# A change to a kernel

A Trainium2 kernel in Tile. Each change is traced through the code before it is run; then its result is given, and at the end why.

## The inputs

From the reference program:

~~~python
D_MODEL = 2048
BATCH = 1
SEQ = 256
DEPTH = 2
HEAD_DIM = 64
N_MIX_HEADS = D_MODEL // HEAD_DIM
A_HEADS = N_MIX_HEADS // 4
A_KV_HEADS = A_HEADS // 4
B_HEADS = N_MIX_HEADS // 4
C_HEADS = N_MIX_HEADS - A_HEADS - B_HEADS
C_KV_HEADS = C_HEADS // 4
A_W = A_HEADS * HEAD_DIM
A_KV_W = A_KV_HEADS * HEAD_DIM
B_W = B_HEADS * HEAD_DIM
C_W = C_HEADS * HEAD_DIM
C_KV_W = C_KV_HEADS * HEAD_DIM
MIX_WIDTH = A_W + B_W + C_W
IN_SIZES = [A_W, A_KV_W, A_KV_W, B_W, B_W, B_W, C_W, C_KV_W, C_KV_W]
IN_WIDTH = sum(IN_SIZES)
IN_SPLITS = [int(v) for v in np.cumsum(IN_SIZES)[:-1]]
WINDOW = 128
A_BLOCK = 128
T5_BUCKETS = 32
T5_MAX_DIST = 128
GRID_W = 64
NA_ROWS_MAX = 8
NA_COLS = 16
NA_QCOLS = 16
C_BLOCK = 128
ROPE_THETA = 10000.0
D_FF = 4 * D_MODEL
EPS = 1e-6
MASK_VALUE = -1e30
kernel_name = "hymba_style_hybrid_encoder"
_drawn_inputs = setup_inputs
def setup_inputs(seed: int = 0) -> dict:
    key = jax.random.key(seed)
    ks = jax.random.split(key, 16)
    f32 = jnp.float32
    def nrm(k, shape, scale):
        return jax.random.normal(k, shape, f32) * scale
    return {
        "x": nrm(ks[0], (BATCH, SEQ, D_MODEL), 1.0),
        "norm_mix": 1.0 + nrm(ks[1], (DEPTH, D_MODEL), 0.02),
        "w_in": nrm(ks[2], (DEPTH, D_MODEL, IN_WIDTH), D_MODEL ** -0.5),
        "a_sink": nrm(ks[3], (DEPTH, A_HEADS), 0.5),
        "t5_table": nrm(ks[4], (T5_BUCKETS, A_HEADS), 0.5),
        "b_rpb": nrm(ks[5], (DEPTH, B_HEADS, 2 * NA_ROWS_MAX - 1, 2 * NA_COLS - 1), 0.5),
        "c_q_gain": 1.0 + nrm(ks[6], (DEPTH, HEAD_DIM), 0.02),
        "c_k_gain": 1.0 + nrm(ks[7], (DEPTH, HEAD_DIM), 0.02),
        "out_gain_a": 1.0 + nrm(ks[8], (DEPTH, A_W), 0.02),
        "out_gain_b": 1.0 + nrm(ks[9], (DEPTH, B_W), 0.02),
        "out_gain_c": 1.0 + nrm(ks[10], (DEPTH, C_W), 0.02),
        "w_o": nrm(ks[11], (DEPTH, MIX_WIDTH, D_MODEL), MIX_WIDTH ** -0.5),
        "norm_mlp": 1.0 + nrm(ks[12], (DEPTH, D_MODEL), 0.02),
        "w_up": nrm(ks[13], (DEPTH, D_MODEL, D_FF), D_MODEL ** -0.5),
        "w_down": nrm(ks[14], (DEPTH, D_FF, D_MODEL), D_FF ** -0.5),
        "norm_final": 1.0 + nrm(ks[15], (D_MODEL,), 0.02),
    }
def setup_inputs(seed=0):
    import zlib
    import numpy as np
    out = dict(_drawn_inputs(seed))
    spreads = {}
    factors = {'a_sink': 8.0,
     'c_q_gain': 5.568,
     'c_k_gain': 5.201,
     'out_gain_a': 6.288,
     'out_gain_b': 6.2,
     'out_gain_c': 4.218,
     'norm_mlp': 3.061,
     'norm_final': 2.754}
    for name, (base, spread) in spreads.items():
        noise = np.random.default_rng([zlib.crc32(name.encode()), seed]).standard_normal(out[name].shape)
        drawn = base * np.exp(spread * noise) if base else spread * noise
        out[name] = __import__('jax').numpy.asarray(drawn.astype(out[name].dtype))
    for name, factor in factors.items():
        out[name] = (out[name] * factor).astype(out[name].dtype)
    return out
~~~

## The kernel

This version passes the check below. Parts that the changes do not touch are left out, as marked.

~~~python
from collections import deque
from contextlib import ExitStack, nullcontext
import numpy as np
import concourse.bass as bass
import concourse.tile as tile
from concourse import mybir
from concourse._compat import with_exitstack
from concourse.masks import make_identity
F32 = mybir.dt.float32
F32R = mybir.dt.float32r
AF = mybir.ActivationFunctionType
ALU = mybir.AluOpType
AX = mybir.AxisListType
P = 128
D = 2048
L = 2
NT = 2
DFF = 8192
EPS = 1e-6
NEG = -1e30
NKB = D // P
IN_CHUNKS = ("qa", "kva", "kvc", "qc0", "qc1", "vb", "b0", "b1")
OUT_ORDER = "ACB"
GROUP_BLOCKS = {"A": (0, 1), "B": (2, 3), "C": (4, 5, 6, 7)}
def f(ap):
    return ap.bitcast(F32)
@with_exitstack
def tile_trunk(ctx: ExitStack, tc: tile.TileContext, x_in, w_in, w_o, w_up, w_down,
               gains, rowp, t5, rpb, gfin, cst, onehot, out):
    nc = tc.nc
    LOOK_LOAD, LOOK_SPLIT, LOOK_PREP, BUDGET = 7, 2, 5, 2.2
    N_WARM = 6
    D_X, D_S, D_SS, D_T, D_PV, D_QK, D_RQ, D_RK, D_SQ, D_R = 6.0, 6.0, 7.0, 18.0, 6.0, 6.0, 24.0, 16.0, 6.0, 4.0
    cp = ctx.enter_context(tc.tile_pool(name="cp", bufs=1))
    wp = ctx.enter_context(tc.tile_pool(name="wp", bufs=1))
    dp = ctx.enter_context(tc.tile_pool(name="dp", bufs=1))
    sp = ctx.enter_context(tc.tile_pool(name="sp", bufs=1))
    pp = ctx.enter_context(tc.tile_pool(name="pp", bufs=1, space=bass.MemoryType.PSUM))
    drp = ctx.enter_context(tc.tile_pool(name="drp", bufs=1, space=bass.MemoryType.DRAM))
    uid = [0]
    def nm(s):
        uid[0] += 1
        return f"{s}_{uid[0]}"
    def big(dt, *shape):
        return dp.tile([P, *shape], dt, tag="big", bufs=24, name=nm("big"))
    def mid(dt, *shape):
        return dp.tile([P, *shape], dt, tag="mid", bufs=6, name=nm("mid"))
    def side(*shape):
        return sp.tile([P, 1024], F32, tag="side", bufs=4, name=nm("side"))
    def spare(dt, h):
        return wp.tile([P, 2, 512], dt, tag=f"spare{h}", bufs=1, name=nm("spare"))
    def small(n):
        return sp.tile([P, n], F32, tag="small", bufs=24, name=nm("sm"))
    def mm_bank():
        return pp.tile([P, 512], F32, tag="bank", bufs=6, name=nm("mm"))
    def tr_bank():
        return pp.tile([P, 512], F32, tag="bank", bufs=6, name=nm("tr"))
    def score_banks():
        return pp.tile([P, 4, 256], F32, tag="S", bufs=1, name=nm("S"))
    ident = cp.tile([P, P], F32, name="ident")
    make_identity(nc, ident)
    gn = cp.tile([P, L, 3, NKB], F32, name="gn")
    x = cp.tile([P, NT, D], F32, name="x")
    cs = cp.tile([P, 320], F32, name="cs")
# ... lines 65 to 67 left out
    rp = cp.tile([P, L, 136], F32, name="rp")
    full = cp.tile([P, P], F32, name="full")
    nc.vector.memset(full, 1.0)
    rrow = cp.tile([P, 256], F32, name="rrow")
    mhalf = cp.tile([P, 16], F32, name="mhalf")
    nc.vector.memset(mhalf, -0.5)
    zero1 = cp.tile([P, 1], F32, name="zero1")
    nc.vector.memset(zero1, 0.0)
    negsink = cp.tile([P, L, 8], F32, name="negsink")
    avec = drp.tile([8, 512], F32, name="avec")
    ctab, stab = {}, {}
    def load_x(c0, c1):
        nc.sync.dma_start(x[:, :, c0:c1], x_in[:, c0:c1].rearrange("(t p) d -> p t d", p=P))
    def setup_loads():
        nc.sync.dma_start(cs, cst)
        nc.sync.dma_start(rp, rowp.rearrange("p (l k) -> p l k", l=L))
    def setup_tables():
        nc.vector.tensor_scalar(negsink, rp[:, :, 0:8], -1.0, None, op0=ALU.mult)
        for l in range(L):
            nc.vector.tensor_scalar(rp[:, l, 8:72], rp[:, l, 8:72], 0.125, None, op0=ALU.mult)
            for which, off in (("q", 8), ("k", 72)):
                g = rp[:, l:l + 1, off:off + 64]
                c = cp.tile([P, NT, 64], F32, name=f"ctab_{which}{l}")
                s = cp.tile([P, NT, 64], F32, name=f"stab_{which}{l}")
# ... lines 92 to 97 left out
    def setup_avec():
        t5x = cp.tile([33, 8], F32, name="t5x")
        nc.vector.memset(t5x[32:33, :], NEG)
        nc.sync.dma_start(t5x[0:32, :], t5)
        oh = dp.tile([33, 512], F32, tag="mid", bufs=6, name="oh")
        nc.sync.dma_start(oh, onehot)
        avs = dp.tile([8, 512], F32, tag="mid", bufs=6, name="avs")
        def mm():
            avp = tr_bank()
            nc.tensor.matmul(avp[0:8, :], t5x, oh, start=True, stop=True)
            nc.vector.tensor_copy(avs, avp[0:8, :])
            nc.sync.dma_start(avec, avs)
        add(mm, cost=0.9, delay=15.0)
# ... lines 111 to 115 left out
    def pinned():
        es = ExitStack()
        if hook[0]:
            for ins in (last_pe[0], last_act[0]):
                if ins is not None:
                    es.enter_context(tc.issue_after(ins))
        return es
    class Piece:
        pass
    def add(fn, cost, after=(), delay=0, front=False):
        p = Piece()
        p.fn, p.cost, p.after, p.delay, p.at, p.done = fn, cost, after, delay, cur[0], None
        bgq.insert(0 if front else len(bgq), p)
        return p
    def emit(p):
        bgq.remove(p)
        cur[0] += p.cost
        p.done = cur[0]
        p.fn()
    def tick():
        cur[0] += 2.6
        spent = 0.0
        for p in list(bgq):
            if spent and spent + p.cost > BUDGET:
                break
            if any(q.done is None for q in p.after):
                continue
            t0 = max([q.done + d for q, d in zip(p.after, p.delay)]) if p.after else p.at + p.delay
            if t0 <= cur[0]:
                emit(p)
                spent += p.cost
    def need(flag):
        while flag not in flags:
            emit(bgq[0])
    def halves(rows):
        return rows.rearrange("p k (s c) -> p s k c", s=2)
    def hprep(key, gcol, j, hT, ss, done, fin_rs, queue=True):
        def sq(t):
            junk = mid(F32, 512)
            last_sq[0] = nc.scalar.activation(junk, x[:, t, j * 512:(j + 1) * 512], AF.Square, bias=zero1[:, 0:1],
                                              accum_out=ss[:, t * 4 + j:t * 4 + j + 1]).ins
            if (j, t) == (3, 1):
                fin_rs()
        def half(h):
            ps = tr_bank()
            psv = ps.rearrange("p (k t c) -> p k t c", k=2, t=NT)
# ... lines 162 to 177 left out
        def p(h):
            half(h)
            flags.add((done, 2 * j + h))
        def p1():
            p(1)
            sq(0)
            sq(1)
# ... lines 185 to 187 left out
        add(p1, 0.45, after=(a,), delay=(0,))
    def mean_eps(ss, n_in, scale):
        tot = small(2)
        nc.vector.tensor_reduce(tot, ss.rearrange("p (t j) -> p t j", t=2), axis=AX.X, op=ALU.add)
        ms = small(2)
        nc.vector.tensor_scalar(ms, tot, scale, EPS, op0=ALU.mult, op1=ALU.add)
        return ms
    def rsqrt(ms, n):
        r = small(n)
        nc.gpsimd.tensor_tensor(r, ms, mhalf[:, 0:n], op=ALU.pow)
        return r
    def q_transposes(src, pr0, qT):
        ps = tr_bank()
        psv = ps.rearrange("p (k t c) -> p k t c", k=2, t=NT)
# ... lines 202 to 205 left out
        for par in range(2):
            lo, hi = 64 * par, 64 * par + 64
            nc.scalar.copy(qT[0:64, par::2, :], psr[lo:hi, :, :])
        for par in range(2):
            lo, hi = 64 * par, 64 * par + 64
            nc.vector.tensor_sub(qT[64:128, par::2, :], psr[lo:hi, :, :], f(qT[0:64, par::2, :]))
    def k_transposes(src, pr0, npr, kh, kl):
        ps = tr_bank()
        psv = ps.rearrange("p (k t c) -> p k t c", k=2, t=NT)
# ... lines 215 to 220 left out
        for rows, z, par in parts:
            nc.scalar.copy(kh[rows, par::2, :], z)
        for rows, z, par in parts:
            nc.vector.tensor_sub(kl[rows, par::2, :], z, f(kh[rows, par::2, :]))
    def v_split(ps, parts, t, r):
        src = [ps[:, c0:c0 + nh * 64].rearrange("p (h d) -> p h d", h=nh) for c0, nh, _ in parts]
        for s, (_, _, V) in zip(src, parts):
            nc.scalar.activation(V[:, t, :, 0, :], s, AF.Copy, scale=r)
        for s, (_, _, V) in zip(src, parts):
            nc.vector.scalar_tensor_tensor(V[:, t, :, 1, :], s, r, f(V[:, t, :, 0, :]),
                                           op0=ALU.mult, op1=ALU.subtract)
    def rope(raw, H, which, l, outs):
# ... lines 233 to 245 left out
        t2 = big(F32, NT, H, 64)
# ... lines 247 to 258 left out
        r = sp.tile([P, n], F32, tag="rq", bufs=3, name=nm("rq"))
# ... lines 260 to 264 left out
    def queue_unit(u, *preps):
        after = list(preps) + last_s[-1:]
        sc = add(lambda: unit_scores(u), 0.87, after=after, delay=[D_S] * len(preps) + [D_SS])
        tr = add(lambda: unit_transp(u), 0.87, after=(sc,), delay=(D_T,))
        add(lambda: unit_pv(u), 0.87, after=(tr,), delay=(D_PV,))
        last_s.append(sc)
    def unit_scores(u):
        S = score_banks()
# ... lines 273 to 310 left out
    def unit_transp(u):
        u.ph = big(F32R, 2, 512)
        u.pl = big(F32R, 2, 512)
        for kb in range(2):
            ps = tr_bank()
            for s in range(4):
                c = u.col(s)
                nc.tensor.transpose(ps[:, c * P:(c + 1) * P], u.p[:, s, kb * P:(kb + 1) * P], ident)
            nc.scalar.copy(u.ph[:, kb, :], ps)
            nc.vector.tensor_sub(u.pl[:, kb, :], ps, f(u.ph[:, kb, :]))
    def unit_pv(u):
# ... lines 322 to 337 left out
        ot = dp.tile([64, 512], F32, tag="mid", bufs=6, name=nm("ot"))
        nc.scalar.copy(ot, ps[64:128, :])
        raw = u.raw()
        for par in range(2):
# ... lines 342 to 351 left out
    def mix_prep(l, grp, blk, raw, mixT, sqacc, done):
        m = big(F32R, 2, 2, 256)
        mixT[blk] = m
        for kk in range(2):
# ... lines 356 to 362 left out
        if first:
            acc = sp.tile([P, 256], F32, tag="sqacc", bufs=3, name=nm("sqacc"))
# ... lines 365 to 370 left out
        if blk == GROUP_BLOCKS[grp][-1]:
            add(lambda: mix_rs(l, grp, acc, done), 0.45, delay=D_SQ)
            flags.add(("mix", l, grp))
    def mix_rs(l, grp, acc, done):
        ps = tr_bank()
        for t in range(NT):
            nc.tensor.matmul(ps[:, t * 64:(t + 1) * 64], acc[:, t * P:(t + 1) * P], full[:, 0:64], start=True, stop=True)
        ms = small(2)
        nc.vector.tensor_scalar(ms, ps[:, 0:128].rearrange("p (t c) -> p t c", t=2)[:, :, 0],
                                1.0 / (256 * len(GROUP_BLOCKS[grp])), EPS, op0=ALU.mult, op1=ALU.add)
        done["r" + grp] = rsqrt(ms, 2)
        flags.add(("mixr", l, grp))
    steps = []
    class Step:
        def __init__(self, src, kk, n, pre, mm, fourth=True, loads=None, prep=None, raw=None, post=None):
            self.src, self.kk, self.n, self.pre, self.mm, self.fourth = src, kk, n, pre, mm, fourth
            self.loads, self.prep, self.raw, self.post = loads or [], prep, raw, post
    def mode_b(banks, h_tile, wh, wl, sub, first, last, n=512, blocks=(0, 1), lo_last=False):
        def one(t, i, part):
            kk = sub[i]
            a = h_tile[i][:, int(part == "lh"), kk, t * P:(t + 1) * P]
            return nc.tensor.matmul(banks[t][:, 0:n], a, (wl if part == "hl" else wh)[:, i, :],
                                    start=first and i == 0 and part == "hh",
                                    stop=last and i == len(sub) - 1 and part == stop).ins
        if hook[0]:
            stop = "hl"
            for part in ("hh", "lh", "hl"):
                with pinned():
                    ins = [one(t, i, part) for t in blocks for i in range(len(sub))]
                last_pe[0] = ins[-1]
                if part == "hh":
                    hook[0]()
            return
        if lo_last:
            stop = "hl"
            for part in ("hh", "lh", "hl"):
                for t in blocks:
                    for i in range(len(sub)):
                        one(t, i, part)
            return
        stop = "lh"
        for t in blocks:
            for i in range(len(sub)):
                for part in ("hh", "hl", "lh"):
                    one(t, i, part)
    state = {}
    def layer_steps(l):
        st = {"hT": [None] * 8, "ss": small(8), "mixT": [None] * 8, "sqacc": {}, "rg": {}, "V": {}, "q": {}, "k": {}}
        state[l] = st
        def rs_mix():
            st["r"] = rsqrt(mean_eps(st["ss"], 4, 1.0 / D), 2)
        def mlp_rs():
            r = rsqrt(mean_eps(st["ss2"], 4, 1.0 / D), 2)
            def rows():
                dg = mid(F32, 2, P)
                for t in range(NT):
                    nc.vector.tensor_scalar(dg[:, t, :], ident, r[:, t:t + 1], None, op0=ALU.mult)
                ps = tr_bank()
                for t in range(NT):
                    nc.tensor.matmul(ps[:, t * P:(t + 1) * P], full, dg[:, t, :], start=True, stop=True)
                nc.vector.tensor_copy(rrow, ps[:, 0:256])
                flags.add(("rrow", l))
            add(rows, 0.45, delay=D_R, front=True)
        st["rs_mix"] = rs_mix
        def proj_evac(name, banks):
# ... lines 436 to 446 left out
            elif name == "vb":
                V = [big(F32R, NT, 4, 2, 64) for _ in range(2)]
# ... lines 449 to 451 left out
            elif name == "kvc":
                raw = mid(F32, NT, 4, 64)
                V = big(F32R, NT, 4, 2, 64)
# ... lines 455 to 460 left out
                def outs(t, a, b):
                    nc.gpsimd.tensor_add(ks[:, t, :].rearrange("p (h d) -> p h d", h=4), a, b)
# ... lines 463 to 466 left out
            elif name in ("qc0", "qc1"):
# ... lines 468 to 472 left out
                def outs(t, a, b):
                    nc.gpsimd.tensor_add(qs[:, t, :].rearrange("p (h d) -> p h d", h=8), a, b)
# ... lines 475 to 477 left out
                for g in range(2):
                    qT = big(F32R, 4, 256)
                    pq = add(lambda g=g, qT=qT: q_transposes(qs, 2 * g, qT), 0.45, delay=D_RQ)
                    for qb in range(2):
                        c0 = qb * 8 + 4 * g
                        queue_unit(g_unit(l, st, "C", 2 * i + g, qb, qT, kh, kl, st["V"]["C"],
                                          rq=rq[:, c0:c0 + 4]), pq, st["kC"])
            elif name == "qa":
                qs = big(F32, NT, 512)
                for t in range(NT):
                    nc.scalar.activation(qs[:, t, :], banks[t], AF.Copy, scale=r[:, t:t + 1])
                st["q"]["A"], st["qA"] = [], []
                for g in range(2):
                    qT = big(F32R, 4, 256)
                    st["q"]["A"].append(qT)
                    st["qA"].append(add(lambda g=g, qT=qT: q_transposes(qs, 2 * g, qT), 0.45, delay=D_QK))
            else:
                ks = mid(F32, NT, P)
                V = mid(F32R, NT, 2, 2, 64)
                for t in range(NT):
                    nc.scalar.activation(ks[:, t, :], banks[t][:, 0:P], AF.Copy, scale=r[:, t:t + 1])
                    v_split(banks[t], [(128, 2, V)], t, r[:, t:t + 1])
                kh, kl = mid(F32R, 2, 256), mid(F32R, 2, 256)
                pk = add(lambda: k_transposes(ks, 0, 1, kh, kl), 0.3, delay=D_QK)
                for g in range(2):
                    bias = bias_a(g)
# ... lines 504 to 506 left out
        for name in IN_CHUNKS:
            wide = name != "kva"
            nk = 2 if wide else 4
            nst = NKB // nk
            n = 512 if wide else 256
            box = {}
            for k in range(nst):
                src = w_in[l, ti]
                ti += 1
                def pre(k=k, nk=nk):
                    need((("mix", l), (k * nk + nk - 1) // 2))
                def mm(wh, wl, k=k, nk=nk, nst=nst, n=n, box=box, name=name):
                    if k == 0:
                        box["b"] = [mm_bank(), mm_bank()]
                    hts = [halves(st["hT"][(k * nk + i) // 2]) for i in range(nk)]
                    mode_b(box["b"], hts, wh, wl, [(k * nk + i) % 2 for i in range(nk)], k == 0, k == nst - 1, n)
                    if k == nst - 1:
                        proj_evac(name, box["b"])
                steps.append(Step(src, nk, n, pre, mm))
        st["hT2"], st["ss2"] = [None] * 8, small(8)
        i = 0
        for grp in OUT_ORDER:
            blks = GROUP_BLOCKS[grp]
            for j in range(4):
                box = {}
                for bi, blk in enumerate(blks):
                    src = w_o[l, i]
                    i += 1
                    def pre(grp=grp):
                        need(("mix", l, grp))
                    def mm(wh, wl, grp=grp, j=j, bi=bi, blk=blk, nb=len(blks), box=box):
                        if bi == 0:
                            box["b"] = [mm_bank(), mm_bank()]
                        mode_b(box["b"], [st["mixT"][blk]] * 2, wh, wl, [0, 1], bi == 0, bi == nb - 1)
                        if bi == nb - 1:
                            need(("mixr", l, grp))
                            r = st["rg"]["r" + grp]
                            for t in range(NT):
                                xs = x[:, t, j * 512:(j + 1) * 512]
                                nc.vector.scalar_tensor_tensor(xs, box["b"][t], r[:, t:t + 1], xs,
                                                               op0=ALU.mult, op1=ALU.add)
                            if grp == OUT_ORDER[-1]:
                                hprep(l, 2, j, st["hT2"], st["ss2"], ("mlp", l), mlp_rs)
                    steps.append(Step(src, 2, 512, pre, mm))
        uT, sT = {}, {}
        def up_steps(g):
            out_, evacs = [], []
            for q in range(4 * g, 4 * g + 4):
                box = {}
                def evac(q=q, box=box):
                    need(("rrow", l))
                    a = mid(F32, 2, 256)
                    for i in range(2):
                        nc.scalar.copy(a[:, i, :], box["b"][i][:, 256:512])
                        nc.vector.tensor_add(a[:, i, :], a[:, i, :], box["b"][i][:, 0:256])
                    nc.vector.scalar_tensor_tensor(
                        a, a, 0.0, rrow.rearrange("p (o c) -> p o c", o=1).to_broadcast([P, 2, 256]),
                        op0=ALU.max, op1=ALU.mult)
                    nc.scalar.activation(a, a, AF.Square, bias=zero1[:, 0:1])
                    u = big(F32R, 2, 2, 256)
                    nc.scalar.copy(u[:, 0], a)
                    nc.vector.tensor_sub(u[:, 1], a, f(u[:, 0]))
                    uT[q] = u
                    if q < 28:
                        sums_of(q, a)
                for s in range(4):
                    def pre(s=s):
                        need((("mlp", l), 2 * s + 1))
                    def mm(wh, wl, s=s, q=q, box=box, evac=evac):
                        if s == 0:
                            box["b"] = [mm_bank(), mm_bank()]
                        for kk in range(4):
                            ht = st["hT2"][2 * s + kk // 2][:, kk % 2, :]
                            for fs in range(2):
                                nc.tensor.matmul(box["b"][fs], wh[:, kk, fs * P:(fs + 1) * P], ht,
                                                 start=s == 0 and kk == 0, stop=False, skip_group_check=True)
                        for kk in range(4):
                            ht = st["hT2"][2 * s + kk // 2][:, kk % 2, :]
                            for fs in range(2):
                                nc.tensor.matmul(box["b"][fs][:, 0:256], wl[:, kk, fs * P:(fs + 1) * P], ht[:, 0:256],
                                                 start=False, stop=s == 3 and kk == 3, skip_group_check=True)
                        if s == 3 and q > 0:
                            evac()
                    out_.append(Step(w_up[l, q * 4 + s], 4, 256, pre, mm, fourth=False,
                                     post=evacs[0] if (q, s) == (1, 0) else None))
                    if s == 0:
                        evacs.append(evac)
            return out_
        def sums_of(q, a):
            v = a.rearrange("p k (t c) -> p (k t) c", t=2)
            sm = mid(F32, 4, P)
            a11, a21, a12 = v[:, 0, :], v[:, 1, :], v[:, 2, :]
            nc.vector.tensor_sub(sm[:, 0:2, :], v[:, 0:4:3, :], v[:, 1:2, :].to_broadcast([P, 2, P]))
            nc.vector.scalar_tensor_tensor(sm[:, 2, :], sm[:, 1, :], -1.0, a11, op0=ALU.mult, op1=ALU.subtract)
            nc.vector.scalar_tensor_tensor(sm[:, 3, :], sm[:, 2, :], -1.0, a12, op0=ALU.mult, op1=ALU.subtract)
            t = big(F32R, 2, 4, P)
            nc.scalar.copy(t[:, 0], sm)
            nc.vector.tensor_sub(t[:, 1], sm, f(t[:, 0]))
            sT[q] = t
        def down_steps(g, js):
            out_ = []
            for j in js:
                box = {}
                for k in range(4):
                    def mm(wh, wl, j=j, k=k, box=box):
                        if k == 0:
                            box["b"] = [mm_bank(), mm_bank()]
                            box["w"] = []
                        final = l == L - 1 and g == 7 and j == 3
                        hts = [uT[4 * g + k]] * 2
                        mode_b(box["b"], hts, wh, wl, [0, 1], k == 0, k == 3, blocks=(0,) if final else (0, 1),
                               lo_last=g < 7)
                        box["w"].append((hts, wh, wl))
                        if k < 3:
                            return
                        def evac(t):
                            xs = x[:, t, j * 512:(j + 1) * 512]
                            nc.vector.tensor_add(xs, xs, box["b"][t])
                        if final:
                            evac(0)
                            final_block(0)
                            tail = [mm_bank(), mm_bank()]
                            for c in range(2):
                                cols = slice(c * 256, c * 256 + 256)
                                for i, (hts, vh, vl) in enumerate(box["w"]):
                                    mode_b([None, tail[c]], hts, vh[:, :, cols], vl[:, :, cols], [0, 1],
                                           i == 0, i == 3, n=256, blocks=(1,))
                                xs = x[:, 1, 1536 + c * 256:1792 + c * 256]
                                nc.vector.tensor_add(xs, xs, tail[c][:, 0:256])
                                square_cols(1, 1536 + c * 256, 256, fin["ss"][:, 7 + c:8 + c])
                            final_block(1)
                            return
                        evac(0)
                        evac(1)
                        if g == 7:
                            layer_end(l, j)
                    out_.append(Step(w_down[l, (g * 4 + j) * 4 + k], 2, 512, None, mm, fourth=g == 7))
            return out_
        def strassen_steps(g):
            raw, t2, box = {}, {}, {}
            def src(par, j, h):
                return w_down[l, g * 16 + (par * 2 + j) * 2 + h]
            def left(name, q):
                if name[0] == "A":
                    t, kk = int(name[1]) - 1, int(name[2]) - 1
                    return [uT[q][:, i, kk, t * P:(t + 1) * P] for i in range(2)]
                return [sT[q][:, i, "3124".index(name[1]), :] for i in range(2)]
            def evac(bank, t, j, sign):
                xs = x[:, t, j * 512:(j + 1) * 512]
                op = nc.vector.tensor_add if sign > 0 else nc.vector.tensor_sub
                op(xs, xs, bank)
            plan = [("P1", "A11", "a", True, (0, 0, 1)), ("P6", "S2", "a", False, (1, 0, 1)),
                    ("P7", "S3", "d", True, (1, 1, -1)), ("P5", "S1", "a", False, (1, 1, -1)),
                    ("P3", "S4", "a", False, (0, 1, -1)), ("P2", "A12", "b", True, (0, 0, 1)),
                    ("P4", "A22", "d", False, (1, 0, 1))]
            out_ = []
            for name, lf, bk, fresh, dst in plan:
                for h in range(2):
                    def mm(wh, wl, name=name, lf=lf, bk=bk, fresh=fresh, dst=dst, h=h):
                        if (name, h) == ("P1", 0):
                            pair = score_banks().rearrange("p (b i) n -> p b (i n)", i=2)
                            box["a"], box["d"] = pair[:, 0], pair[:, 1]
                        if (name, h) == ("P2", 0):
                            box["b"] = mm_bank()
                        o = box[bk]
                        ops = [left(lf, 2 * h + i + 4 * g) for i in range(2)]
                        for a, w in ((0, wh), (1, wh), (0, wl)):
                            for i in range(2):
                                nc.tensor.matmul(o, ops[i][a], w[:, i, :], skip_group_check=True,
                                                 start=fresh and h == 0 and i == 0 and a == 0 and w is wh,
                                                 stop=h == 1 and i == 1 and w is wl)
                        if h == 1:
                            evac(o, *dst)
                    loads, prep, get = [], None, None
                    if name == "P1":
                        loads = [(("B11", h), src(0, 0, h), lambda h=h: spare(F32, h))]
                        get = lambda h=h: raw["B11", h]
                    elif name == "P6":
                        loads = [(("B12", h), src(0, 1, h), None), (("B22", h), src(1, 1, h), None)]
                        def prep(h=h):
                            nc.vector.tensor_add(raw["B11", h], raw["B11", h], raw["B12", h])
                            t2[h] = big(F32, 2, 512)
                            nc.vector.tensor_add(t2[h], raw["B22", h], raw["B11", h])
                        get = lambda h=h: t2[h]
                    elif name == "P7":
                        def prep(h=h):
                            nc.vector.tensor_add(raw["B12", h], raw["B12", h], raw["B22", h])
                        get = lambda h=h: raw["B12", h]
                    elif name == "P5":
                        get = lambda h=h: raw["B11", h]
                    elif name == "P3":
                        get = lambda h=h: raw["B22", h]
                    elif name == "P2":
                        loads = [(("B21", h), src(1, 0, h), None)]
                        get = lambda h=h: raw["B21", h]
                    else:
                        def prep(h=h):
                            nc.vector.tensor_add(t2[h], raw["B21", h], t2[h])
                        get = lambda h=h: t2[h]
                    stp = Step(None, 2, 512, None, mm, fourth=False, prep=prep, raw=get,
                               loads=[(raw, k, v, w) for k, v, w in loads])
                    out_.append(stp)
            return out_
        steps.extend(up_steps(0))
        for g in range(7):
            ss = down_steps(g, (2, 3)) + up_steps(g + 1)
            hs = strassen_steps(g)
            order = [0, 0]
            for p_ in range(7):
                order += [1, 0, 1] + ([0, 0] + [0] * (p_ in (1, 3, 5)) if p_ < 6 else [])
            assert order.count(0) == len(ss) and order.count(1) == len(hs), (order.count(0), order.count(1))
            steps.extend(hs.pop(0) if o else ss.pop(0) for o in order)
        steps.extend(down_steps(7, range(4)))
    def layer_end(l, j):
        if l + 1 < L:
            st = state[l + 1]
            hprep(l + 1, 0, j, st["hT"], st["ss"], ("mix", l + 1), st["rs_mix"])
        else:
            final_chunk(j)
    fin = {}
    def final_chunk(j):
        if not fin:
            fin["ss"] = small(9)
            fin["g"] = [big(F32, 1024) for _ in range(2)]
            for h in range(2):
                nc.sync.dma_start(fin["g"][h], gfin[:, h * 1024:(h + 1) * 1024])
        for t in range(NT):
            square(j, t)
            xs = x[:, t, j * 512:(j + 1) * 512]
            nc.gpsimd.tensor_mul(xs, xs, fin["g"][j // 2][:, (j % 2) * 512:(j % 2) * 512 + 512])
    def square(j, t):
        square_cols(t, j * 512, 512, fin["ss"][:, t * 4 + j:t * 4 + j + 1])
    def square_cols(t, c, n, acc):
        junk = mid(F32, 512)
        nc.scalar.activation(junk[:, 0:n], x[:, t, c:c + n], AF.Square, bias=zero1[:, 0:1], accum_out=acc)
    def final_block(t):
        if t == 0:
            square(3, t)
        tot = small(1)
        nc.vector.tensor_reduce(tot, fin["ss"][:, 4 * t:4 * t + 4 + t], axis=AX.X, op=ALU.add)
        ms = small(1)
        nc.vector.tensor_scalar(ms, tot, 1.0 / D, EPS, op0=ALU.mult, op1=ALU.add)
        r = rsqrt(ms, 1)
        o = out[t * P:(t + 1) * P, :]
        nc.scalar.activation(x[:, t, 1024:1536], x[:, t, 1024:1536], AF.Copy, scale=r)
        xs = x[:, t, 1536:2048]
        nc.vector.scalar_tensor_tensor(xs, xs, r, fin["g"][1][:, 512:1024], op0=ALU.mult, op1=ALU.mult)
        nc.scalar.dma_start(o[:, 1024:2048], x[:, t, 1024:2048])
        nc.vector.tensor_scalar(x[:, t, 0:1024], x[:, t, 0:1024], r, None, op0=ALU.mult)
        nc.sync.dma_start(o[:, 0:1024], x[:, t, 0:1024])
    def bias_a(kv):
        pair = []
        for h in range(2):
            tb = side()[:, 0:768].rearrange("p (h k) -> p h k", h=2)
            nc.sync.dma_start(tb, bass.AP(tensor=avec.tensor, offset=avec.offset + (kv * 4 + 2 * h) * 512,
                                          ap=[[1, P], [512, 2], [1, 384]]))
            pair.append(tb)
        return pair
    def g_unit(l, st, kind, kv, qb, qT, kh, kl, V, bias=None, rq=None):
        u = Unit()
        u.rq = rq
        u.kind, u.l, u.kv, u.qb, u.qT, u.kh, u.kl, u.V = kind, l, kv, qb, qT, kh, kl, V
        u.slot = lambda s: (s, kv, qb)
        u.col = lambda s: s
        u.bias = lambda b: bias[b][:, :, qb * P:qb * P + 256][:, :, ::-1]
        u.last = qb == 1
        key = ("raw", kind, kv)
        def raw():
            if key not in st:
                st[key] = mid(F32, 2, 256)
            return st[key]
        u.raw = raw
        blk = kv + GROUP_BLOCKS[kind][0]
        u.finish = lambda r: mix_prep(l, kind, blk, r, st["mixT"], st["sqacc"], st["rg"])
        return u
    def b_unit(l, st, h0, qT, kh, kl):
        u = Unit()
        u.kind, u.l, u.qT, u.kh, u.kl = "B", l, qT, kh, kl
        hq = h0 % 4
        u.slot = lambda s: (hq + s % 2, hq + s % 2, s // 2)
        u.col = lambda s: (s % 2) * 2 + s // 2
        u.vh = [hq, hq + 1]
        tc_ = big(F32, 2, 6, 64)
        for h in range(2):
            tb = side()
            for rr in range(2):
                off = ((l * 8 + h0 + h) * 15 + rr + 4) * 127
                nc.sync.dma_start(tb[64 * rr:64 * rr + 64, 0:699], bass.AP(
                    tensor=rpb.tensor, offset=rpb.offset + off, ap=[[1, 64], [1, 699]]))
            nc.gpsimd.tensor_add(tc_[:, h], tb[:, 0:762].rearrange("p (a b) -> p a b", b=127)[:, :, 0:64],
                                 mask_b.rearrange("p (o d) -> p o d", o=1).to_broadcast([P, 6, 64]))
        tf = tc_.rearrange("p h a b -> p h (a b)")
        u.bias = lambda b: tf[:, :, b * P:b * P + 256][:, :, ::-1]
        blk = h0 // 4
        key = ("raw", "B", blk)
        u.blk = (h0 // 2) % 2
        u.last = u.blk == 1
        def raw():
            if key not in st:
                st[key] = mid(F32, 2, 256)
            return st[key]
        u.raw = raw
# ... lines 809 to 814 left out
    fourth = [0]
    def load(i, halves=False):
        s = steps[i]
        for d, key, src, make in s.loads:
# ... lines 819 to 823 left out
        w = wp.tile([P, s.kk, s.n], F32, tag="wraw", bufs=5, name=nm("wraw"))
        src = s.src.rearrange("p (k n) -> p k n", k=s.kk)
# ... lines 826 to 828 left out
    def split(i):
# ... lines 830 to 834 left out
        else:
            h = wp.tile([P, s.kk, s.n], F32R, tag="whi", bufs=3, name=nm("whi"))
            lo = wp.tile([P, s.kk, s.n], F32R, tag="wlo", bufs=3, name=nm("wlo"))
# ... lines 838 to 844 left out
    warm = cp.tile([P, 512], F32R, name="warm")
# ... lines 846 to 857 left out
    prep = [hprep(0, 0, j, st0["hT"], st0["ss"], ("mix", 0), st0["rs_mix"], queue=False) for j in range(4)]
# ... lines 859 to 865 left out
    for i, s in enumerate(steps):
# ... lines 867 to 871 left out
        if i < 8:
            def between(i=i):
                todo = [lambda: split(i + 1)] + [lambda: prep[(i + 1) // 2][0]((i + 1) % 2)] * (i < 7)
                for fn in todo if i else todo[::-1]:
                    with pinned():
                        fn()
                for j, t in ([((i - 1) // 2, (i - 1) % 2)] if i else []) + ([(3, 1)] if i == 7 else []):
                    with pinned():
                        prep[j][1](t)
                    last_act[0] = last_sq[0]
            hook[0] = between
            ns = i + 2
        while ns < min(len(steps), i + LOOK_SPLIT + (not s.fourth)):
            split(ns)
            ns += 1
        while npr < min(len(steps), i + LOOK_PREP):
            if steps[npr].prep:
                steps[npr].prep()
            npr += 1
        s.mm(hi_t.pop(i), lo_t.pop(i))
        hook[0] = None
        if s.post:
            s.post()
# ... lines 895 to 901 left out
def _bucket_onehot():
    rel = 255 - np.arange(512)
    n = np.abs(rel)
    nf = np.maximum(n, 1).astype(np.float32)
    large = 8 + (np.log(nf / np.float32(8)) / np.float32(np.log(16.0)) * np.float32(8) + np.float32(1e-5)).astype(np.int32)
    large = np.minimum(large, 15)
    b = np.where(rel > 0, 16, 0) + np.where(n < 8, n, large)
    b = np.where(n <= 128, b, 32)
    return (np.arange(33)[:, None] == b[None, :]).astype(np.float32)
def _consts():
    c = np.zeros((P, 320), np.float32)
    tok = np.arange(256)
    freqs = np.float32(10000.0) ** (-np.arange(0, 32, 2, dtype=np.float32) / np.float32(32))
    for t in range(NT):
        tk = tok[t * P:(t + 1) * P]
        for ax, pos in ((0, tk // 64), (1, tk % 64)):
            ang = pos.astype(np.float32)[:, None] * freqs[None, :]
            co, si = np.cos(ang.astype(np.float64)), np.sin(ang.astype(np.float64))
            o = t * 64 + ax * 32
# ... lines 921 to 924 left out
    col = np.arange(P) % 64
    start = np.clip(col - 8, 0, 48)[:, None]
    key = 63 - np.arange(64)[None, :]
    c[:, 256:320] = np.where((key >= start) & (key < start + 16), 0.0, NEG)
    return c
def _in_columns():
    r = np.arange
    qa, ka, va, qb, kb, vb, qc, kc, vc = 0, 512, 640, 768, 1280, 1792, 2304, 3328, 3584
    cols = {
        "vb": r(vb, vb + 512),
        "b0": np.concatenate([r(qb, qb + 256), r(kb, kb + 256)]),
        "b1": np.concatenate([r(qb + 256, qb + 512), r(kb + 256, kb + 512)]),
        "kvc": r(kc, vc + 256),
        "qc0": r(qc, qc + 512),
        "qc1": r(qc + 512, qc + 1024),
        "qa": r(qa, qa + 512),
        "kva": r(ka, va + 128),
    }
    return [cols[n] for n in IN_CHUNKS]
def _pack(w, nk):
    K, n = w.shape
    return w.reshape(K // (P * nk), nk, P, n).transpose(0, 2, 1, 3).reshape(K // (P * nk), P, nk * n)
def _pack_down(w, g):
    plain = [_pack(w[:, j * 512:(j + 1) * 512], 2) for j in range(4)]
    if g < 7:
        b = w.reshape(8, P, D)
        plain[0:2] = [np.stack([b[[4 * h + par, 4 * h + par + 2], :, j * 512:(j + 1) * 512].transpose(1, 0, 2).reshape(P, 1024)
                                for j in range(2) for h in range(2)]) for par in range(2)]
    return np.concatenate(plain)
def _pack_inputs(inp):
    a = {k: np.asarray(v) for k, v in inp.items()}
    cols = _in_columns()
    o = {}
    o["x"] = a["x"].reshape(256, D)
    o["w_in"] = np.stack([np.concatenate([_pack(a["w_in"][l][:, c], 2 if len(c) == 512 else 4) for c in cols])
                          for l in range(L)])
    rows = {"A": 0, "B": 512, "C": 1024}
    width = {"A": 512, "B": 512, "C": 1024}
    o["w_o"] = np.stack([np.concatenate([
        _pack(a["w_o"][l][rows[g]:rows[g] + width[g], j * 512:(j + 1) * 512], 2)
        for g in OUT_ORDER for j in range(4)]) for l in range(L)])
    o["w_up"] = np.stack([np.concatenate([_pack(a["w_up"][l][:, q * 256:(q + 1) * 256], 4) for q in range(32)])
                          for l in range(L)])
    o["w_down"] = np.stack([np.concatenate([_pack_down(a["w_down"][l][g * 1024:(g + 1) * 1024], g) for g in range(8)])
                            for l in range(L)])
    og = np.concatenate([a["out_gain_a"], a["out_gain_b"], a["out_gain_c"]], axis=1)
    gains = np.stack([a["norm_mix"], og, a["norm_mlp"]], axis=1)
    o["gains"] = gains.reshape(L, 3, NKB, P).transpose(3, 0, 1, 2).reshape(P, L * 3 * NKB)
    rowp = np.concatenate([a["a_sink"], a["c_q_gain"], a["c_k_gain"]], axis=1)
    o["rowp"] = np.broadcast_to(rowp.reshape(1, L * 136), (P, L * 136))
    o["t5"] = a["t5_table"]
    fl = a["b_rpb"][:, :, ::-1, ::-1]
    o["rpb"] = np.pad(fl, ((0, 0), (0, 0), (0, 0), (48, 48))).reshape(L * 8, 15 * 127)
    o["gfin"] = np.broadcast_to(a["norm_final"].reshape(1, D), (P, D))
    o["cst"] = _consts()
    o["onehot"] = _bucket_onehot()
    return {k: np.ascontiguousarray(v) for k, v in o.items()}
_ORDER = ["x", "w_in", "w_o", "w_up", "w_down", "gains", "rowp", "t5", "rpb", "gfin", "cst", "onehot"]
_OUTS = [((256, D), "float32")]
def _build(nc, packed):
    from concourse import mybir as _mybir
    args, arrays = [], {}
    for name in _ORDER:
        a = packed[name]
        arrays[f"in_{name}_dram"] = a
        args.append(nc.dram_tensor(f"in_{name}_dram", a.shape, _mybir.dt.from_np(a.dtype), kind="ExternalInput").ap())
    for i, (shape, dtype) in enumerate(_OUTS):
        dt = _mybir.dt.from_np(np.dtype(dtype))
        args.append(nc.dram_tensor(f"out_{i}_dram", shape, dt, kind="ExternalOutput").ap())
# ... lines 994 to 996 left out
def kernel(**inputs):
    import concourse.bacc as _bacc
    from concourse.bass_utils import run_bass_kernel_spmd as _run
    nc = _bacc.Bacc("TRN2", target_bir_lowering=False, num_devices=1)
    arrays = _build(nc, _pack_inputs(inputs))
    r = _run(nc, [arrays], core_ids=[0])
    return r.results[0]["out_0_dram"].reshape(1, 256, D)
~~~

## The check

Each version is built for the chip and then run in the instruction-level simulator with its race detector on. The run must end, and the outputs must be finite and agree with the reference within bounds. A version can fail by a data race, a semaphore race, a deadlock, NaN or inf, wrong values, a read of memory that it has not written, or a refusal by the build. The simulator fills memory that was never written with NaN and refuses most reads of bytes that still belong to an earlier tile. Tile gives a tile its slot at its first write; tiles of one tag take their slots in the order in which the code first writes them, while other ready work may be reordered; a deadlock over slots is found when the kernel is built.

## Change 1, to the kernel above

~~~diff
--- before.py
+++ after.py
@@ -557,15 +557,16 @@
                     need(("rrow", l))
                     a = mid(F32, 2, 256)
                     for i in range(2):
-                        nc.scalar.copy(a[:, i, :], box["b"][i][:, 256:512])
-                        nc.vector.tensor_add(a[:, i, :], a[:, i, :], box["b"][i][:, 0:256])
+                        nc.scalar.copy(a[:, 1 - i, :], box["b"][i][:, 256:512])
+                        nc.vector.tensor_add(a[:, 1 - i, :], a[:, 1 - i, :], box["b"][i][:, 0:256])
                     nc.vector.scalar_tensor_tensor(
                         a, a, 0.0, rrow.rearrange("p (o c) -> p o c", o=1).to_broadcast([P, 2, 256]),
                         op0=ALU.max, op1=ALU.mult)
                     nc.scalar.activation(a, a, AF.Square, bias=zero1[:, 0:1])
-                    u = big(F32R, 2, 2, 256)
-                    nc.scalar.copy(u[:, 0], a)
-                    nc.vector.tensor_sub(u[:, 1], a, f(u[:, 0]))
+                    u = big(F32R, 2, 512)
+                    n, af = 384 if q < 28 else 512, a.rearrange("p k c -> p (k c)")
+                    nc.scalar.copy(u[:, 0, 0:n], af[:, 0:n])
+                    nc.vector.tensor_sub(u[:, 1, 0:n], af[:, 0:n], f(u[:, 0, 0:n]))
                     uT[q] = u
                     if q < 28:
                         sums_of(q, a)
@@ -595,17 +596,17 @@
         def sums_of(q, a):
             v = a.rearrange("p k (t c) -> p (k t) c", t=2)
             sm = mid(F32, 4, P)
-            a11, a21, a12 = v[:, 0, :], v[:, 1, :], v[:, 2, :]
-            nc.vector.tensor_sub(sm[:, 0:2, :], v[:, 0:4:3, :], v[:, 1:2, :].to_broadcast([P, 2, P]))
-            nc.vector.scalar_tensor_tensor(sm[:, 2, :], sm[:, 1, :], -1.0, a11, op0=ALU.mult, op1=ALU.subtract)
+            a12, a11 = v[:, 0, :], v[:, 2, :]
+            nc.vector.tensor_sub(sm[:, 0:2, :], v[:, 1:3, :], v[:, 3:4, :].to_broadcast([P, 2, P]))
+            nc.vector.scalar_tensor_tensor(sm[:, 2, :], sm[:, 0, :], -1.0, a11, op0=ALU.mult, op1=ALU.subtract)
             nc.vector.scalar_tensor_tensor(sm[:, 3, :], sm[:, 2, :], -1.0, a12, op0=ALU.mult, op1=ALU.subtract)
             t = big(F32R, 2, 4, P)
             nc.scalar.copy(t[:, 0], sm)
             nc.vector.tensor_sub(t[:, 1], sm, f(t[:, 0]))
             sT[q] = t
-        def down_steps(g, js):
+        def down_steps(g):
             out_ = []
-            for j in js:
+            for j in range(4):
                 box = {}
                 for k in range(4):
                     def mm(wh, wl, j=j, k=k, box=box):
@@ -613,9 +614,8 @@
                             box["b"] = [mm_bank(), mm_bank()]
                             box["w"] = []
                         final = l == L - 1 and g == 7 and j == 3
-                        hts = [uT[4 * g + k]] * 2
-                        mode_b(box["b"], hts, wh, wl, [0, 1], k == 0, k == 3, blocks=(0,) if final else (0, 1),
-                               lo_last=g < 7)
+                        hts = [uT[4 * g + k].rearrange("p s (k c) -> p s k c", k=2)] * 2
+                        mode_b(box["b"], hts, wh, wl, [1, 0], k == 0, k == 3, blocks=(0,) if final else (0, 1))
                         box["w"].append((hts, wh, wl))
                         if k < 3:
                             return
@@ -629,7 +629,7 @@
                             for c in range(2):
                                 cols = slice(c * 256, c * 256 + 256)
                                 for i, (hts, vh, vl) in enumerate(box["w"]):
-                                    mode_b([None, tail[c]], hts, vh[:, :, cols], vl[:, :, cols], [0, 1],
+                                    mode_b([None, tail[c]], hts, vh[:, :, cols], vl[:, :, cols], [1, 0],
                                            i == 0, i == 3, n=256, blocks=(1,))
                                 xs = x[:, 1, 1536 + c * 256:1792 + c * 256]
                                 nc.vector.tensor_add(xs, xs, tail[c][:, 0:256])
@@ -640,25 +640,25 @@
                         evac(1)
                         if g == 7:
                             layer_end(l, j)
-                    out_.append(Step(w_down[l, (g * 4 + j) * 4 + k], 2, 512, None, mm, fourth=g == 7))
+                    out_.append(Step(w_down[l, (g * 4 + j) * 4 + k], 2, 512, None, mm))
             return out_
-        def strassen_steps(g):
-            raw, t2, box = {}, {}, {}
+        def strassen_steps(g, half):
+            raw, t2, box, done = {}, {}, {}, set()
             def src(par, j, h):
-                return w_down[l, g * 16 + (par * 2 + j) * 2 + h]
+                return w_down[l, g * 16 + half * 8 + (par * 2 + j) * 2 + h]
             def left(name, q):
                 if name[0] == "A":
-                    t, kk = int(name[1]) - 1, int(name[2]) - 1
-                    return [uT[q][:, i, kk, t * P:(t + 1) * P] for i in range(2)]
-                return [sT[q][:, i, "3124".index(name[1]), :] for i in range(2)]
+                    b = ("12", "22", "11").index(name[1:]) * P
+                    return [uT[q][:, i, b:b + P] for i in range(2)]
+                return [sT[q][:, i, "1324".index(name[1]), :] for i in range(2)]
             def evac(bank, t, j, sign):
-                xs = x[:, t, j * 512:(j + 1) * 512]
-                op = nc.vector.tensor_add if sign > 0 else nc.vector.tensor_sub
+                xs = x[:, t, half * 1024 + j * 512:half * 1024 + (j + 1) * 512]
+                op = nc.gpsimd.tensor_add if sign > 0 else nc.gpsimd.tensor_sub
                 op(xs, xs, bank)
-            plan = [("P1", "A11", "a", True, (0, 0, 1)), ("P6", "S2", "a", False, (1, 0, 1)),
-                    ("P7", "S3", "d", True, (1, 1, -1)), ("P5", "S1", "a", False, (1, 1, -1)),
-                    ("P3", "S4", "a", False, (0, 1, -1)), ("P2", "A12", "b", True, (0, 0, 1)),
-                    ("P4", "A22", "d", False, (1, 0, 1))]
+            plan = [("P1", "A11", "a", True, (0, 0, 1)), ("P7", "S3", "d", True, (1, 1, -1)),
+                    ("P6", "S2", "a", False, (1, 0, 1)), ("P2", "A12", "b", True, (0, 0, 1)),
+                    ("P5", "S1", "a", False, (1, 1, -1)), ("P4", "A22", "d", False, (1, 0, 1)),
+                    ("P3", "S4", "a", False, (0, 1, -1))]
             out_ = []
             for name, lf, bk, fresh, dst in plan:
                 for h in range(2):
@@ -681,42 +681,48 @@
                     if name == "P1":
                         loads = [(("B11", h), src(0, 0, h), lambda h=h: spare(F32, h))]
                         get = lambda h=h: raw["B11", h]
-                    elif name == "P6":
+                    elif name == "P7":
                         loads = [(("B12", h), src(0, 1, h), None), (("B22", h), src(1, 1, h), None)]
                         def prep(h=h):
+                            assert ("P1", h) in done
                             nc.vector.tensor_add(raw["B11", h], raw["B11", h], raw["B12", h])
+                            nc.vector.tensor_add(raw["B12", h], raw["B12", h], raw["B22", h])
+                        get = lambda h=h: raw["B12", h]
+                    elif name == "P6":
+                        def prep(h=h):
                             t2[h] = big(F32, 2, 512)
                             nc.vector.tensor_add(t2[h], raw["B22", h], raw["B11", h])
                         get = lambda h=h: t2[h]
-                    elif name == "P7":
-                        def prep(h=h):
-                            nc.vector.tensor_add(raw["B12", h], raw["B12", h], raw["B22", h])
-                        get = lambda h=h: raw["B12", h]
                     elif name == "P5":
                         get = lambda h=h: raw["B11", h]
                     elif name == "P3":
                         get = lambda h=h: raw["B22", h]
                     elif name == "P2":
                         loads = [(("B21", h), src(1, 0, h), None)]
+                        def prep(h=h):
+                            assert ("P6", h) in done
+                            nc.gpsimd.dma_start(t2[h], src(1, 0, h).rearrange("p (k n) -> p k n", k=2),
+                                                accum_op=ALU.add)
                         get = lambda h=h: raw["B21", h]
                     else:
-                        def prep(h=h):
-                            nc.vector.tensor_add(t2[h], raw["B21", h], t2[h])
                         get = lambda h=h: t2[h]
-                    stp = Step(None, 2, 512, None, mm, fourth=False, prep=prep, raw=get,
+                    def operand(get=get, key=(name, h)):
+                        done.add(key)
+                        return get()
+                    stp = Step(None, 2, 512, None, mm, fourth=False, prep=prep, raw=operand,
                                loads=[(raw, k, v, w) for k, v, w in loads])
                     out_.append(stp)
             return out_
         steps.extend(up_steps(0))
         for g in range(7):
-            ss = down_steps(g, (2, 3)) + up_steps(g + 1)
-            hs = strassen_steps(g)
+            ss = up_steps(g + 1)
+            hs = strassen_steps(g, 0) + strassen_steps(g, 1)
             order = [0, 0]
-            for p_ in range(7):
-                order += [1, 0, 1] + ([0, 0] + [0] * (p_ in (1, 3, 5)) if p_ < 6 else [])
+            for p_ in range(14):
+                order += [1, 0, 1] + [0] * (p_ == 6) if p_ < 13 else [1, 1]
             assert order.count(0) == len(ss) and order.count(1) == len(hs), (order.count(0), order.count(1))
             steps.extend(hs.pop(0) if o else ss.pop(0) for o in order)
-        steps.extend(down_steps(7, range(4)))
+        steps.extend(down_steps(7))
     def layer_end(l, j):
         if l + 1 < L:
             st = state[l + 1]
@@ -945,12 +951,12 @@
     K, n = w.shape
     return w.reshape(K // (P * nk), nk, P, n).transpose(0, 2, 1, 3).reshape(K // (P * nk), P, nk * n)
 def _pack_down(w, g):
-    plain = [_pack(w[:, j * 512:(j + 1) * 512], 2) for j in range(4)]
-    if g < 7:
-        b = w.reshape(8, P, D)
-        plain[0:2] = [np.stack([b[[4 * h + par, 4 * h + par + 2], :, j * 512:(j + 1) * 512].transpose(1, 0, 2).reshape(P, 1024)
-                                for j in range(2) for h in range(2)]) for par in range(2)]
-    return np.concatenate(plain)
+    if g == 7:
+        return np.concatenate([_pack(w[:, j * 512:(j + 1) * 512], 2) for j in range(4)])
+    b = w.reshape(8, P, D)
+    return np.stack([b[[4 * h + par, 4 * h + par + 2], :, (2 * half + j) * 512:(2 * half + j + 1) * 512]
+                     .transpose(1, 0, 2).reshape(P, 1024)
+                     for half in range(2) for par in range(2) for j in range(2) for h in range(2)])
 def _pack_inputs(inp):
     a = {k: np.asarray(v) for k, v in inp.items()}
     cols = _in_columns()
~~~

### Trace

1. The hunks, in diff order.
- `evac` in `up_steps`: the two feature halves of `a` swap (`1 - i`). `u` becomes `big(F32R, 2, 512)`, and only 384 columns are written for `q < 28`. Tags mid and big.
- `sums_of`: new indices into `v`, and the order of `sm` rows 0 and 1 swaps.
- `down_steps(g)`: all four `j`, a rearranged `uT`, `sub` `[1, 0]`, no `lo_last`, default `fourth`.
- `strassen_steps(g, half)`: source offset `half * 8`, new block offsets in `left`, `evac` on `nc.gpsimd` reading PSUM tag S or bank, and a reordered plan.
- Preps: P7 does two adds, P6 makes `t2`, and P2 issues an accumulating DMA into `t2`. Asserts on `done`.
- `order`: 14 products against 16 up steps.
- `_pack_down`: packs both column halves for `g < 7`.

2. Layout of `a`. Box bank i holds feature block i. With `a[:, 1 - i, :]`, the view `v` has v0 = feature 1, tokens 0 (A12); v1 = feature 1, tokens 1 (A22); v2 = feature 0, tokens 0 (A11); v3 = feature 0, tokens 1 (A21). `u` keeps columns 0 to 383, which are A12, A22 and A11. Does any reader take the unwritten columns 384 to 511? `left` uses `("12", "22", "11").index(...) * P`, so 0, 128 or 256, each with width 128. The highest column is 383. `down_steps` runs only for g = 7, where q is 28 to 31 and n is 512. No unwritten byte is read.

3. Sums. Old: sm0 = A11 - A21 (S3), sm1 = A22 - A21 (S1), sm2 = -S1 - A11, sm3 = -S2 - A12, looked up with "3124". New: sm0 = `v[:, 1]` - v3 = A22 - A21 = S1, and sm1 = `v[:, 2]` - v3 = A11 - A21 = S3. Then sm2 = -sm0 - A11 = S2 and sm3 = -S2 - A12 = S4. The lookup "1324" sends 1 to 0, 3 to 1, 2 to 2 and 4 to 3. The values match.

4. Down steps, g = 7. In `mode_b`, weight i = 0 (feature 0) pairs with `sub[0]` = 1, and feature 0 is at k = 1 in `u`. Weight i = 1 pairs with k = 0. This agrees, and the tail call uses the same `[1, 0]`. Without `lo_last`, `stop = "lh"` is the last part issued for i = 1, so the group closes on its last matmul.

5. Order count. `[1, 0, 1] + [0] * (p_ == 6) if p_ < 13 else [1, 1]` parses with the conditional outermost. Zeros: 2 + 13 + 1 = 16, which equals 4 q times 4 s. Ones: 26 + 2 = 28, which equals 14 products times 2. The assertion holds.

6. Do the `done` asserts hold? Positions in a group are P1 at 2 and 4, P7 at 5 and 7, P6 at 8 and 10, P2 at 11 and 13. All neighbours have `fourth=False`, so before preps at step i the splits reach i + 2, and preps reach i + 4. P7 h0 (5) is prepared at i = 1 and P1 h0 (2) is already split. P7 h1 (7) is prepared at i = 3, with P1 h1 (4) split. P2 h0 (11) is prepared at i = 7, with P6 h0 (8) split; P2 h1 (13) at i = 9, with P6 h1 (10) split. The second half starts at 24 after the extra zero at 23 and has the same spacing: 24, 26, 27, 29. This assumes `raw` is called in `split`, whose lines are left out; the printed `s.mm(hi_t.pop(i), lo_t.pop(i))` needs a split first.

7. Operand chain. P7's prep makes B11 + B12, then B12 + B22, the second reading B12 after the first. P6 makes t2 = B22 + (B11 + B12), as before. P4 needs B21 + t2. The DMA adds `src(1, 0, h)` into t2 with `accum_op=ALU.add`. It is issued from GpSimd, and the Trainium skill's DMA page allows accumulation only there; both sides are F32 and the destination is SBUF. The write depends on P6's split having read t2, an ordinary tile dependence, and P4's split reads t2 after the DMA. No gap in ordering appears.

8. Bank chain. Bank a takes P1, P6, P5, P3 in that order, and the evacuations after P1, P6, P5 and P3 keep their destinations. Bank d takes P7 then P4, and bank b takes P2. `start` is set only for P1, P7 and P2, h = 0. `a` and `d` are separate 2 KiB banks of the 4 KiB S tile, so no start clears another group.

9. Packing. For g < 7, the stack order is half, par, j, h, giving index half * 8 + (par * 2 + j) * 2 + h, the same as `src`. It totals 16 rows. For g = 7, the plain order gives j * 4 + k. Both concatenate.

10. Evacuation engine. The new lines are `op = nc.gpsimd.tensor_add if sign > 0 else nc.gpsimd.tensor_sub` and `op(xs, xs, bank)`. What memory is `bank`? The call is `evac(o, *dst)` with `o = box[bk]`. `box["a"]` and `box["d"]` are slices of `score_banks()`, allocated by `pp.tile([P, 4, 256], ...)`, and `pp` has `space=bass.MemoryType.PSUM`. `box["b"]` is `mm_bank()`, also in `pp`. So the third operand is PSUM in every one of the 14 evacuations per group, first met in P1, h = 1, g = 0, layer 0. The PSUM page of the Trainium skill states that GpSimd has no PSUM read port and that such an operand fails the back end's verifier. Does any branch avoid it? Both sign branches name `nc.gpsimd`, and the engine is explicit, so nothing reroutes it. The other GpSimd adds printed read SBUF tiles (`tc_`, `x`, `ks`). Nothing closes this one.

11. Weighing. Algebra, packing, order, written columns and DMA ordering hold on the printed lines. The GpSimd read of PSUM is certain on every schedule and is met while building, ahead of any simulated value. The forecast is a refusal by the build over an operand the hardware does not allow.

Verdict before the run: the build refuses it (chance of passing: 2 in 100).

### Result

The version was refused by the build.

~~~text
ValueError: I-3914 (InstTensorTensor): ins[1], tensor 'S_769_3871', is in PSUM, which the Pool engine (nc.gpsimd) cannot read or write, and the compiler refuses it. Issue this instruction on nc.vector or nc.scalar, or give it a tensor in SBUF
  line 1001, in _build: tile_trunk(tc, *args)
  line 897, in tile_trunk: s.mm(hi_t.pop(i), lo_t.pop(i))
  line 679, in mm: evac(o, *dst)
  line 657, in evac: op(xs, xs, bank)
~~~

## Trying a fix

Step 10 found this fault: the Pool engine cannot read ins[1], the `bank` operand. The named tensor `S_769_3871` is the `score_banks()` tile behind `box["a"]`, read at line 657 through the `evac` called at line 679. Returning both branches to `nc.vector` covers `box["b"]` and `box["d"]` too.

~~~diff
--- before.py
+++ after.py
@@ -654,5 +654,5 @@
             def evac(bank, t, j, sign):
                 xs = x[:, t, half * 1024 + j * 512:half * 1024 + (j + 1) * 512]
-                op = nc.gpsimd.tensor_add if sign > 0 else nc.gpsimd.tensor_sub
+                op = nc.vector.tensor_add if sign > 0 else nc.vector.tensor_sub
                 op(xs, xs, bank)
             plan = [("P1", "A11", "a", True, (0, 0, 1)), ("P7", "S3", "d", True, (1, 1, -1)),
~~~

VectorE may read one PSUM operand beside `x` in SBUF, so all 14 evacuations per group become legal, with unchanged arithmetic and no new tile. The refusal may have hidden another fault: the "big" tag reaches about 24 of 24 slots in the second half if the left-out `hT2` tiles use it, and the accumulating DMA into `t2` is untested. The traced order and slot releases still favour a pass. Chance of passing: 85 in 100.

The patched version passed the check.

The pass confirms that the refusal came from GpSimd reading PSUM in `evac`, and that the "big" slots and the accumulating DMA into `t2` hold under the check; nothing was run on a chip. The patch cures the fault, since no evacuation is left on GpSimd. It takes back the move of these adds and subtractions to GpSimd and keeps the rest of the change. The first message also allowed giving the instruction an SBUF tensor instead.

## Why change 1 failed

The rule that decides the case is that GpSimd has no PSUM read or write port, so no GpSimd instruction may take a PSUM operand. The message states it, and so does the Trainium skill's page on PSUM. Before the change, `evac` used `nc.vector.tensor_add` and `nc.vector.tensor_sub`, and VectorE may read PSUM for one tensor input.

On a chip. The build refuses this version, so no program exists and nothing reaches a chip.

The trace in hindsight. Step 10 decided it: it followed `bank` through `box[bk]` to `pp` and to the PSUM space, and counted 14 evacuations per group (7 products, 2 halves), which recounts correctly.

One side remark in step 10 is false: "The other GpSimd adds printed read SBUF tiles (`tc_`, `x`, `ks`)". `tc_` and `ks` are destinations of those adds, and `x` is read by `nc.gpsimd.tensor_mul`.

Step 6 rested on the left-out lines of `split`, and said so. The patched version keeps the new algebra, order, packing, asserts and accumulating DMA, so the check accepts what steps 2 to 9 closed. The message names an S tile and no product; that it belongs to P1 of layer 0 follows from the order of the steps, because P1 is the first product to call `evac`.

To carry over. When a change moves an instruction to `nc.gpsimd`, trace every operand, through closures and dictionaries, to the pool that allocated it, because a PSUM operand there is refused by the build.
